# A change to a kernel

A Trainium2 kernel in raw Bass. Each change is traced through the code before it is run; then its result is given, and at the end why.

## The inputs

From the reference program:

~~~python
D_MODEL = 1024
BATCH = 1
SEQ = 256
DEPTH = 2
N_MIXERS = 2
N_A_LAYERS = (DEPTH + 1) // 2
N_B_LAYERS = DEPTH // 2
EPS = 1e-6
HG_HEADS = 6
HG_KDIM = 128
HG_VDIM = 128
HG_CHUNK = 64
HG_F = HG_HEADS * HG_KDIM
HG_V = HG_HEADS * HG_VDIM
MLA_HEADS = 6
MLA_Q_LORA = 384
MLA_KV_LORA = 256
MLA_NOPE = 128
MLA_ROPE = 64
MLA_QK = MLA_NOPE + MLA_ROPE
MLA_VDIM = 128
ROPE_THETA = 10000.0
Q_BLOCK = 128
MEM_LEN = 256
MEM_HEADS = 4
MEM_HDIM = 64
MEM_W = MEM_HEADS * MEM_HDIM
MIX_W = 768
OUT_W = MIX_W + MEM_W
HG_IN_W = 2 * HG_F + 2 * HG_V + MEM_W
MLA_IN_W = MLA_Q_LORA + MLA_KV_LORA + MLA_ROPE + MEM_W
D_FF = 2816
CONV_W = 3
DEPTH_2 = 1
CHUNK = 64
D_PLE = 256
D_CONV = 512
CONV_WIDTH = 31
N_HEADS_GLA = 4
D_GLA_K = 256
D_GLA_V = 512
HEAD_K = D_GLA_K // N_HEADS_GLA
HEAD_V = D_GLA_V // N_HEADS_GLA
GATE_RANK = 16
GATE_TAU = 16.0
D_MIX = D_CONV + D_GLA_V
D_IN = 2 * D_CONV + 2 * D_GLA_K + 2 * D_GLA_V + GATE_RANK
_drawn_inputs = setup_inputs
def setup_inputs(seed=0):
    out = dict(first_inputs(seed))
    for name, value in second_inputs(seed + 1).items():
        if name != "x":
            out[name + "_2"] = value
    return out
def setup_inputs(seed=0):
    import zlib
    import numpy as np
    out = dict(_drawn_inputs(seed))
    spreads = {}
    factors = {'mix_norm_g': 3.113,
     'mem_norm_g': 8.0,
     'mem_q_norm_g': 8.0,
     'mem_k_norm_g': 8.0,
     'conv_b': 2.706,
     'hg_out_norm_g': 4.366,
     'mla_qa_norm_g': 8.0,
     'mla_kva_norm_g': 8.0,
     'mla_q_norm_g': 8.0,
     'mla_k_norm_g': 8.0,
     'ffn1_norm_2': 3.646,
     'conv_b_2': 17.719,
     'conv_ln_g_2': 128.215,
     'conv_ln_b_2': 200.0,
     'gate_b_2': 5.132,
     'gla_norm_2': 31.392,
     'ffn2_norm_2': 27.147,
     'ple_norm_2': 200.0,
     'ffn_norm_g': 3.608,
     'mix_norm_2': 3.178,
     'gate_w_up_2': 2.836,
     'p_2': 4.297,
     'ple_w_gate_2': 6.14,
     'ple_w_proj_2': 4.305}
    for name, (base, spread) in spreads.items():
        noise = np.random.default_rng([zlib.crc32(name.encode()), seed]).standard_normal(out[name].shape)
        drawn = base * np.exp(spread * noise) if base else spread * noise
        out[name] = __import__('jax').numpy.asarray(drawn.astype(out[name].dtype))
    for name, factor in factors.items():
        out[name] = (out[name] * factor).astype(out[name].dtype)
    return out
~~~

## The kernel

This version passes the check below. Parts that the changes do not touch are left out, as marked.

~~~python
from contextlib import ExitStack
import numpy as np
import concourse.bass as bass
from concourse import mybir
F32 = mybir.dt.float32
F32R = mybir.dt.float32r
BF16 = mybir.dt.bfloat16
I32 = mybir.dt.int32
U8 = mybir.dt.uint8
ALU = mybir.AluOpType
ACT = mybir.ActivationFunctionType
AX = mybir.AxisListType.X
P = 128
S = 256
T = S // P
D = 1024
KT = D // P
EPS = 1e-6
UNIT = 3072
PIECE = UNIT // 3
NC3 = UNIT // KT
SLOTS = 3
D_FF = 2816
CH = D_FF // P
FFN_UNITS = CH + 1
HEADS = 6
HW = HEADS * P
MEM_HEADS, MEM_HD, MEM_W = 4, 64, 256
# ... lines 29 to 35 left out
U_F = 0
U_MEM0 = 2
U_Q = 4
U_I = 6
U_MEM1 = 8
U_G = 10
U_OUT0 = 12
U_FFN0 = U_OUT0 + 3
U_MLA = U_FFN0 + FFN_UNITS
U_UQ = U_MLA + 3
U_UKV = U_UQ + 2
U_OUT1 = U_UKV + 1
# ... lines 48 to 50 left out
U_OUT2 = U_IN2 + 7
U_FFN3 = U_OUT2 + 3
U_PROJ = U_FFN3 + FFN_UNITS
U_GATE = U_PROJ + 1
UNITS = U_GATE + 3
SWAPPED = {U_OUT2: U_OUT2 + 2, U_OUT2 + 2: U_OUT2, U_UQ + 1: U_UKV, U_UKV: U_UQ + 1}
R_UKV, R_UQ1 = U_UQ + 1, U_UKV
# ... lines 58 to 74 left out
def extent(u, p):
    if u in (U_FFN0, U_FFN1, U_FFN2, U_FFN3):
        used = 2 * PIECE
# ... lines 78 to 84 stand in the diff
    def __init__(self, sem):
        self.sem, self.n, self.turn, self.per = sem, 0, None, 0
    def inc(self, ins):
        ins.then_inc(self.sem, 1)
        self.n += 1
        return self.n
# ... lines 91 to 97 left out
def build(nc, stream, vectors, masks, x_in, mem_in, pos_in, ple_in, fin_in, out):
    with ExitStack() as ctx:
        def sb(name, shape, dt=F32):
            return ctx.enter_context(nc.sbuf_tensor(name, shape, dt))
        sems = {}
        def sem(name):
            if name not in sems:
                sems[name] = ctx.enter_context(nc.semaphore(name))
            return sems[name]
        raw = sb("raw", [P, SLOTS, UNIT])
        w_hi = sb("w_hi", [P, SLOTS, UNIT], F32R)
        w_lo = sb("w_lo", [P, SLOTS, UNIT], F32R)
        x = sb("x", [P, T, D])
        h_both = sb("h_both", [P, KT, 2, S], F32R)
        h_hi, h_lo = h_both[:, :, 0, :], h_both[:, :, 1, :]
        y_hi = sb("y_hi", [P, KT, S], F32R)
        y_lo = sb("y_lo", [P, KT, S], F32R)
        mem_k = sb("mem_k", [P, 2, 2, S])
        mem_v = sb("mem_v", [P, 2, T, MEM_W])
# ... lines 117 to 122 stand in the diff
        arena = sb("arena", [P, 9984])
        ps = ctx.enter_context(nc.psum_tensor("ps", [P, 8, 512], F32))
# ... lines 125 to 132 left out
        def A(at, *shape):
            return room(arena, at, shape)
# ... lines 135 to 138 left out
        ident, causal, tri, ones = V("ident", 0, P), V("causal", 0, P), V("tri", 0, P), V("ones", 0, P)
        xn, junk = A(0, T, D), A(2048, T, D)
        sq_out, rb = A(7168, 4, 512), A(5632, S)
        NORM = small[:, 200:202]
# ... lines 143 to 145 left out
        mk_tok = [mem_k[:, l, :, :] for l in range(2)]
        msk_f = A(256, NM)
        tr = [A(960 + 64 * i, T, HALF) for i in range(4)]
        hq, hk = A(0, HEADS, S), A(1536, HEADS, S)
        hD, hR = A(3072, HEADS, S), A(4608, HEADS, S)
        hE = A(6144, HEADS, S)
        hA = A(7680, HEADS * T, P)
        hO = A(9216, HEADS, P)
        hv, qm0 = room(xflat, 0, (T, HW)), room(xflat, 1536, (T, MEM_W))
        ho, hsq, hg = A(3072, T, HW), A(4608, T * HEADS, P), A(0, T, HW)
# ... lines 156 to 196 left out
        rings = [sem(f"raw_loaded{i}") for i in range(SLOTS)]
        s_hi, s_lo, s_used = sem("hi_ready"), sem("lo_ready"), sem("unit_used")
        s_evac, s_chain = sem("unit_evacuated"), sem("dve_chain")
# ... lines 200 to 232 left out
        GATE_ENDS = ((0, 0, 512, 5), (0, 512, 1024, 6), (1, 0, 512, 7), (1, 512, 768, 0), (1, 768, 1024, 1))
        GLA_UNITS = ((6, 7), (4, 5, 3), (0, 1, 2))
        GLA_ORDER = [k for ks in GLA_UNITS for k in ks]
        GT_BANK, K7_BANK = (6, 4), (4, 6)
# ... lines 237 to 247 stand in the diff
            return v.rearrange("p h (b z m) -> p (h b) z m", z=2, m=m)[:, :, 1, :]
        def left(v, m):
# ... lines 250 to 252 left out
        def _(sp):
            i0 = _cols["ident"][0]
            for t in range(T):
                sp.dma_start(x[:, t, :], x_in[:, t, :]).then_inc(sem(f"x_loaded{t}"), 16)
                if t == 0:
                    sp.dma_start(ident, vectors[:, i0:i0 + P]).then_inc(sem("ident_loaded"), 16)
# ... lines 259 to 262 left out
            for a, b in ((KT, i0), (i0 + P, NV)):
                sp.dma_start(vec[:, a:b], vectors[:, a:b]).then_inc(sem("vec_loaded"), 16)
# ... lines 265 to 269 left out
            def turns(a, b):
                with sp.Fori(0, b - a) as i:
                    for s in range(SLOTS):
                        u = a * SLOTS + SLOTS + s
                        sp.wait_ge(s_lo, i * 9 + (3 * (u - SLOTS) + 3))
                        sp.dma_start(raw[:, s, :], stream[bass.ds(i * SLOTS + u, 1)].rearrange("a p n -> p (a n)"))\
                            .then_inc(rings[s], 16)
            def one(u):
                sp.wait_ge(s_lo, (u - SLOTS) * 3 + 3)
                sp.dma_start(raw[:, u % SLOTS, :], stream[SWAPPED.get(u, u)]).then_inc(rings[u % SLOTS], 16)
# ... lines 280 to 285 left out
            turns(at - 1, UNITS // SLOTS - 1)
            for u in range(UNITS // SLOTS * SLOTS, UNITS):
# ... lines 288 to 290 left out
                sp.dma_start(out[t * P:(t + 1) * P, half * 512:half * 512 + 512],
                             xn[:, t, half * 512:half * 512 + 512]).then_inc(sem("out_stored"), 16)
# ... lines 293 to 308 stand in the diff
        @block.tensor
        def _(pe):
            def pieces(u, end):
                return u * 3 + -(-end // PIECE)
            def three(o, lh, ll, rh, rl, start, stop):
                pe.matmul(o, lh, rh, start=start, stop=False, skip_group_check=True)
                pe.matmul(o, lh, rl, start=False, stop=False, skip_group_check=True)
                return pe.matmul(o, ll, rh, start=False, stop=stop, skip_group_check=True)
            def full(o, l, r, start=True, stop=True):
                return pe.matmul(o, l, r, start=start, stop=stop, skip_group_check=True)
            def rows(u, c0, n, banks, ah, al, kts=KT, width=NC3, col=0, norm=None, part=None):
                s = u % SLOTS
                for k in range(*(part or (0, kts))):
                    r = slice(k * width + c0, k * width + c0 + n)
                    if k == 0 or pieces(u, r.stop) > pieces(u, r.stop - width):
                        pe.wait_ge(s_lo, pieces(u, r.stop))
                    if norm is not None and k == 2:
                        turn_rest(norm)
                    if norm is not None:
                        pe.wait_ge(sem("hT_ready"), KT * norm + k + 1)
                    for t in range(T):
# ... lines 330 to 335 stand in the diff
                for k in range(KT):
                    r = slice(k * NC3 + j * P, k * NC3 + j * P + P)
                    if k == 0 or pieces(u, r.stop) > pieces(u, r.stop - NC3):
                        pe.wait_ge(s_lo, pieces(u, r.stop))
                    if norm is not None:
                        pe.wait_ge(sem("hT_ready"), KT * norm + k + 1)
                    m = three(o, w_hi[:, s, r], w_lo[:, s, r], h_hi[:, k, :], h_lo[:, k, :], k == 0, k == KT - 1)
                return m
# ... lines 344 to 354 left out
            def kt_major(u, ah, al, ready, banks=(0, 1, 2, 3), norm=None, units=((0, 1, 2), (3, 4, 5), (6, 7)),
                         midway=None):
                def part(k, e, s, n, start, last):
                    t, half = LAST[n]
                    tt, r = slice(t * P, (t + 1) * P), slice(e + half * 512, e + half * 512 + 512)
                    return three(ps[:, banks[2 * t + half], :], ah[:, k, tt], al[:, k, tt],
                                 w_hi[:, s, r], w_lo[:, s, r], start, last)
                for at, ks in enumerate(units):
                    s, whole = (u + at) % SLOTS, ks if at < 2 else ks[:-2]
                    for k in whole:
                        e = (k - min(ks)) * D
                        pe.wait_ge(s_lo, pieces(u + at, e + D))
# ... lines 367 to 371 left out
                    if at < 2:
                        m.then_inc(s_used, 1)
                a, b = ks[-2:]
                for half in range(2):
                    for k in (a, b):
                        e = (k - min(ks)) * D
                        if half == 0:
                            pe.wait_ge(s_lo, pieces(u + 2, e + D))
                            ready(k)
                        for n in (2 * half, 2 * half + 1):
                            m = part(k, e, s, n, False, k == b)
                            if k == b:
                                m.then_inc(s_used if n == 3 else sem("sum_ready"), 1)
# ... lines 385 to 395 left out
            def turn(i, n):
# ... lines 397 to 402 left out
                for k in range(4 * half, 4 * half + 4):
                    m = pe.transpose(xt(i, k)[:, t * P:(t + 1) * P], x[:, t, k * P:(k + 1) * P], ident)
                    if t and k % 2:
                        m.then_inc(sem("xT_ready"), 1)
# ... lines 407 to 413 stand in the diff
                def lo_at(r, j, p):
                    return 3 * (U0 + j) + p + 1 if r is None else r * 9 + (3 * (U0 + j) + p + 1)
                def up_part(j, z, k):
                    s, a = (U0 + j) % SLOTS, slice(z * PIECE + k * P, z * PIECE + k * P + P)
                    return three(ps[:, 4 + j % 3, z * S:(z + 1) * S], w_hi[:, s, a], w_lo[:, s, a],
                                 h_hi[:, k, :], h_lo[:, k, :], k == 0, k == KT - 1)
# ... lines 420 to 426 left out
                def up(r, j):
# ... lines 428 to 430 left out
                    for z in range(2):
                        pe.wait_ge(s_lo, lo_at(r, j, z))
# ... lines 433 to 444 left out
                def first_up():
                    pe.wait_ge(s_lo, lo_at(None, 0, 1))
# ... lines 447 to 456 left out
                def down(r, j):
                    s, g = (U0 + j + 1) % SLOTS, j % 3
                    pe.wait_ge(s_lo, lo_at(r, j + 1, 2))
                    pe.wait_ge(sem("g_lo_done"), n0 + j + 1 if r is None else r * 3 + (n0 + j + 1))
                    for n, (t, half) in enumerate(LAST):
                        tt = slice(t * P, (t + 1) * P)
# ... lines 463 to 465 left out
                    m.then_inc(s_used, 1)
                def last_downs():
                    for half in range(2):
                        for j in (CH - 2, CH - 1):
# ... lines 470 to 473 left out
                            for t in range(T):
                                if half == 0 and j == CH - 1:
                                    pe.wait_ge(sem(("last_lo_done", "g_lo_done")[t]), (i + 1, n0 + CH)[t])
                                tt = slice(t * P, (t + 1) * P)
# ... lines 478 to 562 left out
            def beside_memory(k):
# ... lines 564 to 567 left out
                    ma_transposes(0)
                if k == 5:
# ... lines 570 to 587 stand in the diff
                        pe.wait_ge(sem("hT_ready"), k + 1)
                        for j in range(3):
                            r = slice(k * NC3 + j * P, k * NC3 + j * P + P)
# ... lines 591 to 598 stand in the diff
                        for t in range(T):
                            if k == 0:
                                pe.wait_ge(sem("mem_factors"), t + 1)
                            m = full(ps[:, 4 + k // 2, (k % 2) * S + t * P:(k % 2) * S + (t + 1) * P],
# ... lines 603 to 605 left out
                if u == U_Q:
                    mem_keys(0)
# ... lines 608 to 614 stand in the diff
                m_ = 1 << l
                for i in range(3):
# ... lines 617 to 629 left out
            pe.wait_ge(s_evac, EV[U_Q])
# ... lines 631 to 633 left out
            pe.wait_ge(s_evac, EV[U_Q + 1])
# ... lines 635 to 638 left out
            for l in range(LEVELS):
# ... lines 640 to 644 left out
                if l in (4, 5):
                    if l == 4:
                        pe.wait_ge(s_evac, EV[HG_UNITS[2]])
                    m = rows(U_G, 0, 384, (4, 5), h_hi, h_lo, part=(4 * (l - 4), 4 * (l - 3)))
                    if l == 5:
                        m.then_inc(s_used, 1)
                elif l == 6:
                    pe.wait_ge(s_evac, EV[HG_UNITS[3]])
# ... lines 653 to 657 left out
                if l >= 2:
                    pe.wait_ge(s_evac, EV[HG_UNITS[l - 2]])
# ... lines 660 to 662 left out
                    pe.wait_ge(sem("pred_done"), 5)
                if u in (U_I, U_I + 1):
# ... lines 665 to 674 stand in the diff
                for h in range(HEADS):
                    o = ps[:, 2 * t + h // 4, (h % 4) * P:(h % 4 + 1) * P]
                    hs = slice(h * P, (h + 1) * P)
                    if t:
                        full(o, hO[:, h, :], hv[:, 0, hs], True, False)
                    m = full(o, hA[:, h * T + t, :], hv[:, t, hs], t == 0, True)
# ... lines 681 to 683 left out
            for t in range(T):
                tt = slice(t * P, (t + 1) * P)
                for k in range(4, KT):
                    r = slice(k * NC3, k * NC3 + 384)
                    pe.wait_ge(s_lo, pieces(U_G + 1, r.stop))
                    m = three(ps[:, 6 + t, 0:384], h_hi[:, k, tt], h_lo[:, k, tt], w_hi[:, s, r], w_lo[:, s, r],
                              False, k == KT - 1)
                m.then_inc(s_used if t else sem("gate_half"), 1)
            pe.wait_ge(s_evac, EV[U_G])
            ma_queries(0)
            for h in range(HEADS):
                if h == 2:
                    pe.wait_ge(s_evac, EV[U_G + 1])
# ... lines 697 to 705 left out
            def c_transposes(i0, i1):
                for i in range(i0, i1):
                    src = cq[:, :, i * P:(i + 1) * P] if i < 3 else ckv[:, :, (i - 3) * P:(i - 2) * P]
                    b, col = ((6, 0), (6, S), (7, 0), (1, 0), (1, S))[i]
# ... lines 710 to 713 left out
            rows(U_MLA, 0, 384, (2, 4), h_hi, h_lo, norm=2).then_inc(s_used, 1)
            rows(U_MLA + 1, 0, 320, (3, 1), h_hi, h_lo).then_inc(s_used, 1)
            pe.wait_ge(s_evac, EV[U_MLA])
            c_transposes(0, 3)
            rows(U_MLA + 2, 0, MEM_W, (2, 0), h_hi, h_lo).then_inc(s_used, 1)
            pe.wait_ge(s_evac, EV[U_MLA + 1])
            c_transposes(3, 5)
            ckv_hi, ckv_lo = y_hi[:, 3:5, :], y_lo[:, 3:5, :]
            def head_T(h):
# ... lines 723 to 726 left out
                for b, nope, rot in ((2, q[:, :, h * QK:h * QK + P], q[:, :, h * QK + P:(h + 1) * QK]),
                                     (3, kv[:, :, h * 256:h * 256 + P], r)):
                    for n, (src, w) in enumerate(((nope, P), (rot, ROPE))):
                        for t in range(T):
                            m = pe.transpose(ps[0:w, b, n * S + t * P:n * S + (t + 1) * P], src[:, t, :], ident)
                m.then_inc(sem("qkT_ready"), 1)
            def head_S(h):
                r = qkT[h % 2]
# ... lines 735 to 742 stand in the diff
                        tt, ss = slice(t * P, t * P + P), slice(s_ * P, s_ * P + P)
                        m = full(bank[:, n * P:(n + 1) * P], r[0:w, a, tt], r[0:w, b, ss], False, part == 1)
# ... lines 745 to 754 left out
            def head_O(h):
# ... lines 756 to 761 left out
                full(ps[:, 6 + h % 2, P:S], kv[:, 1, vs], pT[:, 2, :], False, True).then_inc(sem("mla_o_ready"), 1)
# ... lines 763 to 765 left out
            rows(U_UQ, 0, 384, (4, 5), y_hi, y_lo, 3, 768).then_inc(sem("uq_ready"), 1)
            pe.wait_ge(sem("cT_done"), 3)
            keys_values(0, (7, 1)).then_inc(sem("ukv_ready"), 1)
            pe.wait_ge(s_evac, EV[U_MLA + 2])
            rows(U_UQ, 384, 384, (6, 0), y_hi, y_lo, 3, 768).then_inc(s_used, 1)
# ... lines 771 to 773 left out
            keys_values(2, (7, 1)).then_inc(s_used, 1)
            head_T(0)
            pe.wait_ge(s_evac, EV[U_UQ])
            pe.wait_ge(sem("k_sums"), 2)
            rows(R_UQ1, 0, 384, (6, 5), y_hi, y_lo, 3, 384).then_inc(s_used, 1)
# ... lines 779 to 781 left out
            pe.wait_ge(s_evac, EV[R_UKV])
# ... lines 783 to 785 left out
            pe.wait_ge(s_evac, EV[R_UQ1])
# ... lines 787 to 860 left out
            def pair_scores(bank, lhs, rhs):
                for par in range(2):
                    r = slice(par * 64, par * 64 + 64)
                    for f in range(2):
                        for t in range(T):
                            tt = slice(t * P, (t + 1) * P)
# ... lines 867 to 870 left out
            rows(U_IN2 + 5, 0, 384, (0, 2), h_hi, h_lo).then_inc(s_used, 1)
            conv(0, 3)
            pe.wait_ge(s_evac, EV[U_IN2 + 5])
# ... lines 874 to 888 left out
            rows(U_IN2 + 6, 0, 384, (0, 1), h_hi, h_lo, part=(2, KT)).then_inc(s_used, 1)
            conv(7, 13)
            pe.wait_ge(s_evac, EV[U_IN2 + 6])
# ... lines 892 to 902 left out
            def gla_y(k):
# ... lines 904 to 918 left out
                elif at == 2:
                    pe.wait_ge(sem("ysq_done"), 4)
                    for t in range(T):
                        for i in range(4):
                            m = full(ps[:, 7, S + t:S + t + 1], csq[:, i, t * P:(t + 1) * P], ones[:, 0:1], i == 0, i == 3)
                    m.then_inc(sem("var_ready"), 1)
# ... lines 925 to 931 stand in the diff
            ffn(3)
            s = U_PROJ % SLOTS
            for k in range(2):
                pe.wait_ge(s_lo, pieces(U_PROJ, (k + 1) * D))
                for n, (t, half) in enumerate(((0, 0), (0, 1), (1, 0), (1, 1))):
                    tt = slice(t * P, (t + 1) * P)
                    r = slice(k * D + half * 512, k * D + half * 512 + 512)
# ... lines 939 to 942 left out
            m.then_inc(s_used, 1)
            pe.wait_ge(sem("hT_ready"), KT * 7 + KT)
            def gate_part(k, n):
                t, a, b, bank = GATE_ENDS[n]
                s, e, tt = (U_GATE + k // 3) % SLOTS, (k % 3) * D, slice(t * P, (t + 1) * P)
# ... lines 948 to 950 left out
            for k in range(KT):
                pe.wait_ge(s_lo, pieces(U_GATE + k // 3, (k % 3) * D + D))
# ... lines 953 to 956 left out
            for n in range(2, 5):
                if n == 4:
                    pe.wait_ge(s_evac, EV[U_PROJ])
# ... lines 960 to 963 left out
        def _(act):
            evac = Count(s_evac)
            def copy(o, i, scale=1.0):
                return act.activation(o, i, ACT.Copy, scale=scale)
            def hi(r, u, p, up_done=False):
# ... lines 969 to 976 left out
                if u >= SLOTS and (p == 2 or (p == 0 and not up_done)):
                    act.wait_ge(s_used, u - 2 if r is None else r * 3 + (u - 2))
                a = extent(u, p) if r is None else slice(p * PIECE, (p + 1) * PIECE)
                copy(w_hi[:, s, a], raw[:, s, a]).then_inc(s_hi, 1)
            def split(u):
                for p in range(3):
                    hi(None, u, p)
            def unit(u, *moves):
                split(u + 2)
                evac_only(u, *moves)
            def evac_only(u, *moves):
                act.wait_ge(s_used, u + 1)
                for move in moves[:-1]:
                    move()
                evac.inc(moves[-1]())
# ... lines 992 to 1031 left out
            def ffn(i):
# ... lines 1033 to 1035 left out
                def body(r, j):
# ... lines 1037 to 1078 left out
                    copy(y_hi[:, g, :], gg[:, g, :]).then_inc(sem("g_hi_done"), 1)
# ... lines 1080 to 1091 left out
            def mem_kT(l):
                act.wait_ge(sem("mkT_ready"), l + 1)
                copy(mem_k[:, l, :, :].rearrange("p a b -> p (a b)"), ps[:, 4 + l, :], V("mk", l)).then_inc(sem("mkT_done"), 1)
# ... lines 1095 to 1097 left out
            def mem_attention(l):
# ... lines 1099 to 1113 left out
                copy(y_hi[:, 6:8, :].rearrange("p a b -> p (a b)"), ps[:, 4, :]).then_inc(sem("ma_y_hi"), 1)
# ... lines 1115 to 1122 left out
            act.activation(memn[:, 0:4, :].rearrange("p a b -> p (a b)"), mem[:, 0, :], ACT.Square,
                           scale=D ** -0.5, accum_out=small[:, 6:7]).then_inc(sem("mss_done"), 1)
            split(U_F + 1)
            def forget(n):
                h = 3 * n
                unit(U_F + n,
                     lambda: act.activation(hk[:, h:h + 2, :].rearrange("p a b -> p (a b)"), ps[:, 2 * n, :], ACT.Sigmoid),
                     lambda: act.activation(hk[:, h + 2, :], ps[:, 2 * n + 1, 0:S], ACT.Sigmoid))
# ... lines 1131 to 1134 left out
                m.then_inc(sem("memn_done"), 1)
            for k in range(KT):
# ... lines 1137 to 1148 stand in the diff
                act.wait_ge(sem("fg_done"), half + 1)
                v = hD[:, 3 * half:3 * half + 3, :].rearrange("p a b -> p (a b)")
                act.activation(v, v, ACT.Ln).then_inc(sem("ln_done"), 1)
            act.wait_ge(sem("masks_cast"), 1)
            def queries(n):
                h = 3 * n
                evac_only(U_Q + n,
                          lambda: act.activation(hq[:, h:h + 2, :].rearrange("p a b -> p (a b)"), ps[:, 2 * n, :], ACT.Silu),
                          lambda: act.activation(hq[:, h + 2, :], ps[:, 2 * n + 1, 0:S], ACT.Silu))
            split(U_Q + 2)
            queries(0)
            mem_kT(0)
            def exps(l):
                m = 1 << l
                for half in range(2):
                    hh = slice(3 * half, 3 * half + 3)
                    if l:
                        act.wait_ge(sem("upd_done"), 2 * (l - 1) + half + 1)
# ... lines 1167 to 1173 stand in the diff
                return [lambda t=t: copy(dst[:, t, a:a + n], ps[:, b + t, col:col + n]) for t in range(T)]
            def normed(dst, banks, n):
                return [lambda t=t: copy(dst[:, t, 0:n], ps[:, banks[t], 0:n], NORM[:, t:t + 1]) for t in range(T)]
            exps(0)
            queries(1)
            for l in range(LEVELS - 1):
                exps(l + 1)
                if l == 0:
                    split(U_Q + 3)
                if l >= len(HG_UNITS):
                    continue
                u = HG_UNITS[l]
                b = 4 if l % 2 == 0 else 6
# ... lines 1187 to 1195 stand in the diff
            def gate(n):
                for t in range(T):
                    if n and t == 0:
                        act.wait_ge(sem("gate_half"), 1)
                    else:
                        act.wait_ge(s_used, U_G + n + 1)
# ... lines 1202 to 1217 left out
            for h in range(HEADS):
                act.wait_ge(sem("yT_ready"), h // 2 + 1)
                copy(y_hi[:, h, :], ps[:, YT_BANK[h // 2], (h % 2) * S:(h % 2) * S + S], V("hgn")).then_inc(sem("y_hi_done"), 1)
# ... lines 1221 to 1235 left out
            def c_high(i0, i1):
                for i in range(i0, i1):
                    b, col = ((6, 0), (6, S), (7, 0), (1, 0), (1, S))[i]
                    act.wait_ge(sem("cT_ready"), (1, 1, 2, 3, 3)[i])
                    g = V("qa", i) if i < 3 else V("kva", i - 3)
                    copy(y_hi[:, i, :], ps[:, b, col:col + S], g).then_inc(sem("cT_hi_done"), 1)
# ... lines 1242 to 1375 left out
            def tap_diags(a, b):
                for n in range(a, b):
# ... lines 1378 to 1380 left out
                    copy(tapd[:, n % 7, :], ident, V("dw", i * TAPS + tap)).then_inc(sem("tap_ready"), 1)
# ... lines 1382 to 1389 left out
            act.activation(ec, ec, ACT.Exp, scale=1.0 / 16).then_inc(sem("gexp_done"), 1)
# ... lines 1391 to 1397 stand in the diff
                m = copy(gA[par][CHUNK:P, :, CHUNK:P], low[CHUNK:P, :, CHUNK:P])
# ... lines 1399 to 1428 left out
            for n, i in enumerate(GLA_ORDER[4:]):
                act.wait_ge(sem("yn_done"), n + 1)
                act.activation(csq[:, i, :], cy[:, i, :], ACT.Silu, scale=V("lng", i), bias=V("lnb", i)).then_inc(sem("cs_done"), 1)
                act.wait_ge(sem("cs_done"), n + 1)
                copy(y_hi[:, i, :], csq[:, i, :]).then_inc(sem("y_hi_done"), 1)
# ... lines 1434 to 1440 left out
            copy(y_hi[:, 3:5, :].rearrange("p a b -> p (a b)"), ps[:, 7, :]).then_inc(sem("ple_hi_done"), 1)
# ... lines 1442 to 1450 left out
            def end_sigmoid(n):
                t, a, b, bank = GATE_ENDS[n]
                act.wait_ge(sem("gate_sum"), n + 1)
                act.activation(sg[:, t, a:b], ps[:, bank, 0:b - a], ACT.Sigmoid,
                               scale=NORM[:, t:t + 1]).then_inc(sem("sg_done"), 1)
# ... lines 1456 to 1475 left out
        def _(dve):
# ... lines 1477 to 1488 left out
            def split(u):
                for p in range(3):
                    lo(None, u, p)
# ... lines 1492 to 1520 left out
                    dve.wait_ge(sem("ident_loaded"), 16)
# ... lines 1522 to 1561 left out
            def ffn(i):
# ... lines 1563 to 1565 left out
                def body(r, j):
# ... lines 1567 to 1581 left out
                    if cw:
                        marks = []
                        for tap in (1, 0):
                            for z in range(2):
                                col = _cols[cw][0] + 8 * j + 4 * z + tap
# ... lines 1587 to 1609 left out
                    if r is None and j == CH - 1:
                        for t in range(T):
                            tt = slice(t * P, (t + 1) * P)
# ... lines 1613 to 1625 left out
                    dve.tensor_tensor(y_lo[:, g, :], gg[:, g, :], y_hi[:, g, :], ALU.subtract).then_inc(sem("g_lo_done"), 1)
# ... lines 1627 to 1640 left out
            def head_sums(sq, groups, w):
                v = sq.rearrange("p t (h w) -> p (t h) w", w=w)
# ... lines 1643 to 1649 stand in the diff
                v = src.rearrange("p t (h w) -> p (t h) w", w=MEM_HD)
                dve.tensor_tensor(v, v, small[:, 72:80].unsqueeze(2).to_broadcast([P, 8, MEM_HD]), ALU.mult).then_inc(sem("mk_done"), 1)
            def ma_queries(l):
                qm = (qm0, qm1)[l]
# ... lines 1654 to 1657 left out
                dve.tensor_tensor(v, v, small[:, 72:80].unsqueeze(2).to_broadcast([P, 8, MEM_HD]), ALU.mult).then_inc(sem("ma_q_done"), 1)
# ... lines 1659 to 1695 left out
            dve.wait_ge(sem("vec_loaded"), 16 * 2)
# ... lines 1697 to 1700 left out
            dve.tensor_tensor(e.rearrange("p (l h) -> p l h", h=HEADS), lg,
                                  small[:, 162:168].unsqueeze(1).to_broadcast([P, 3, HEADS]), ALU.subtract).then_inc(sem("lb_max"), 1)
# ... lines 1703 to 1767 left out
            def update(l, half):
# ... lines 1769 to 1772 left out
                dve.tensor_tensor(rD, rD, lD[:, :, m - 1:m].to_broadcast([P, n, m]), ALU.add).then_inc(sem("upd_done"), 1)
# ... lines 1774 to 1780 left out
            dve.wait_ge(s_evac, EV[U_Q])
# ... lines 1782 to 1787 left out
            update(0, 1)
            dve.wait_ge(s_evac, EV[U_Q + 1])
# ... lines 1790 to 1796 stand in the diff
                for half in range(2):
                    n = 2 * l + half
                    bank = n % 4 if l else 6 + half
                    dve.wait_ge(sem("level_ready"), n + 1)
                    if l < LEVELS - 1:
                        dst = hA[:, 6 * half:6 * half + 6, :].rearrange("p a (b z m) -> p a b z m", z=2, m=m)[:, :, :, 1, :]
                        mk = msk[:, l * 64:(l + 1) * 64].rearrange("p (b m) -> p b m", m=m).unsqueeze(1)\
                            .to_broadcast([P, 6, 64 // m, m])
                        src = ps[:, bank, 0:384].rearrange("p (a b m) -> p a b m", a=6, m=m)
                        dve.copy_predicated(dst, mk, src).then_inc(sem("pred_done"), 1)
                    else:
                        dve.tensor_copy(hO[:, 3 * half:3 * half + 3, :].rearrange("p a b -> p (a b)"),
                                            ps[:, bank, 0:384]).then_inc(sem("pred_done"), 1)
# ... lines 1810 to 1833 left out
            for half in range(2):
                for t in range(T):
                    if half and t == 0:
                        dve.wait_ge(sem("gate_first"), 1)
                    else:
                        dve.wait_ge(s_evac, EV[U_G + half])
# ... lines 1840 to 1880 left out
            def c_low(i0, i1):
                for i in range(i0, i1):
                    b, col = ((6, 0), (6, S), (7, 0), (1, 0), (1, S))[i]
# ... lines 1884 to 1956 left out
            def head_S(h):
                dve.wait_ge(sem("mla_s_ready"), h + 1)
                c, f = 2 * (h % 2), q_factor(0, h) - h % 2
                bank = ps[:, h % 2, :].rearrange("p (a b) -> p a b", b=P)
# ... lines 1961 to 2197 left out
            squares(junk[:, 1, 768:1024], x[:, 1, 768:1024], small[:, 4:5], 1.0 / D).then_inc(sem("last_square"), 1)
# ... lines 2199 to 2202 left out
def lay_out(i):
    def grid(w, cols=None):
        k, n = w.shape
        g = w.reshape(k // P, P, n).transpose(1, 0, 2)
        return g if cols is None or cols == n else np.concatenate(
            [g, np.zeros((P, k // P, cols - n), w.dtype)], axis=2)
    def unit(*parts):
        flat = [p.reshape(P, -1) for p in parts]
        n = sum(p.shape[1] for p in flat)
        return np.concatenate(flat + [np.zeros((P, UNIT - n), np.float32)], axis=1)
    def model(w, a, b, w2=None, a2=0, b2=0):
        parts = [w[:, a:b]] + ([w2[:, a2:b2]] if w2 is not None else [])
        return unit(grid(np.concatenate(parts, axis=1), NC3))
# ... lines 2216 to 2218 left out
    def ffn(w_up, w_down):
        units = []
        for c in range(FFN_UNITS):
            parts = []
            for z in range(2):
                a = z * D_FF + c * P
                parts.append(grid(w_up[:, a:a + P]) if c < CH else np.zeros((P, PIECE), np.float32))
            parts.append(w_down[(c - 1) * P:c * P] if c else np.zeros((P, PIECE), np.float32))
            units.append(unit(*parts))
# ... lines 2228 to 2237 stand in the diff
    u += [unit(grid(uq[:, 0:768])), unit(grid(uq[:, 768:1152])), unit(grid(ukv))]
    u += kt_major(i["w_out"][1]) + ffn(i["w_up"][1], i["w_down"][1])
# ... lines 2240 to 2252 left out
    def col(g):
# ... lines 2254 to 2294 left out
    tok = lambda a: a.reshape(T, P, -1).transpose(1, 0, 2)
# ... lines 2296 to 2314 left out
~~~

## The check

Each version is built for the chip and then run in the instruction-level simulator with its race detector on. The run must end, and the outputs must be finite and agree with the reference within bounds. A version can fail by a data race, a semaphore race, a deadlock, NaN or inf, wrong values, a read of memory that it has not written, or a refusal by the build. The simulator fills memory that was never written with NaN and refuses most reads of bytes that still belong to an earlier tile.

## Change 1, to the kernel above

~~~diff
--- before.py
+++ after.py
@@ -78,7 +78,7 @@
     elif u in (U_FFN0 + CH, U_FFN1 + CH, U_FFN2 + CH, U_FFN3 + CH):
         used = UNIT if p == 2 else 0
     else:
-        used = {U_UQ: 3 * 768, R_UQ1: 3 * 384, U_OUT0 + 2: 2 * D, U_OUT1 + 2: 2 * D, U_OUT2: 2 * D,
+        used = {U_MEM0 + 1: PIECE, U_UQ: 3 * 768, R_UQ1: 3 * 384, U_OUT0 + 2: 2 * D, U_OUT1 + 2: 2 * D, U_OUT2: 2 * D,
                 U_PROJ: 2 * D, U_GATE + 2: 2 * D}.get(u, UNIT)
     return slice(p * PIECE, p * PIECE + min(max(used - p * PIECE, 2), PIECE))
 class Count:
@@ -117,6 +117,7 @@
         vec = sb("vec", [P, NV])
         msk = sb("msk", [P, NM], U8)
         zero = sb("zero", [P, P], BF16)
+        mask_b = sb("mask_b", [P, 2, P], BF16)
         trig = sb("trig", [P, 2, T, HALF])
         small = sb("small", [P, 208])
         mk_flat = sb("mk_sq", [P, T * MEM_W])
@@ -237,11 +238,12 @@
         LN = small[:, 144:146]
         YT_BANK = (4, 6, 7)
         HG_UNITS = [U_I, U_I + 1, U_MEM1, U_MEM1 + 1, U_G, U_G + 1]
+        Q_BANK, OWN_BANK = {1: 2, 4: 2, 5: 0}, (2, 3, 0)
         IN2_TILES = (U_IN2, U_IN2 + 1, U_IN2 + 3, U_IN2 + 4)
         TILE_BANKS = ((4, 2), (3, 1), (0, 2), (3, 1))
         SPREAD = (1, 3, 4, 5, 6)
         PE_TAPS = [(3, tap) for tap in range(TAPS)] + [(2, tap) for tap in range(SHARED)]
-        PLAIN = [0, 1, 2, 3, 4, 5] + HG_UNITS + [U_MLA, U_MLA + 1, U_MLA + 2, U_UQ, U_UQ + 1, U_UKV] + \
+        PLAIN = [0, 1, 3, 4, 5] + HG_UNITS + [U_MLA, U_MLA + 1, U_MLA + 2, U_UQ, U_UQ + 1, U_UKV] + \
                 [U_IN2, U_IN2 + 1, U_IN2 + 2, U_IN2 + 3, U_IN2 + 5, U_IN2 + 6, U_PROJ]
         EV = {u: i + 1 for i, u in enumerate(PLAIN)}
         def right(v, m):
@@ -293,16 +295,20 @@
             sp.wait_ge(sem("out_stored"), 16 * 2 * T)
         @block.gpsimd
         def _(pool):
-            pool.memset(zero[:, :], 0.0).then_inc(sem("zero_set"), 1)
+            pool.memset(zero[:, :], 0.0).then_inc(sem("pool_done"), 1)
             pool.wait_ge(sem("memT_lo_done"), 2)
-            pool.memset(A(4608, HEADS * S), 0.0).then_inc(sem("r_zero"), 1)
+            pool.memset(A(4608, HEADS * S), 0.0).then_inc(sem("pool_done"), 1)
+            pool.wait_ge(sem("ident_loaded"), 16)
+            pool.wait_ge(sem("vec_loaded"), 16 * 2)
+            pool.tensor_copy(mask_b[:, 0, :], ident)
+            pool.tensor_copy(mask_b[:, 1, :], causal).then_inc(sem("pool_done"), 1)
             pool.wait_ge(sem("hg_o_ready"), T + 1)
             pool.wait_ge(sem("ma_qT_ready"), 1)
             pool.dma_start(x[:, :, :], x_in).then_inc(sem("x_back"), 16)
             pool.wait_ge(sem("late_factors"), LATE.index(3) + 1)
             for par in range(2):
                 m = pool.memset(gA[par][CHUNK:P, :, 0:CHUNK], 0.0)
-            m.then_inc(sem("gA_clear"), 1)
+            m.then_inc(sem("pool_done"), 1)
             pool.wait_ge(sem("late_factors"), LATE.index(6) + 1)
             pool.dma_start(ple, ple_in).then_inc(sem("ple_loaded"), 16)
             pool.dma_start(fin, fin_in).then_inc(sem("fin_loaded"), 16)
@@ -330,6 +336,16 @@
                         tt = slice(t * P, (t + 1) * P)
                         m = three(ps[:, banks[t], col:col + n], ah[:, k, tt], al[:, k, tt],
                                   w_hi[:, s, r], w_lo[:, s, r], k == 0, k == kts - 1)
+                return m
+            def mem_rows(l, part, banks):
+                u = (U_MEM0, U_MEM1)[l] + part
+                for k in ((0, 1, 2, 3, 4, 5), (6, 7))[part]:
+                    a = (k - 6 * part) * 2 * MEM_W
+                    pe.wait_ge(s_lo, pieces(u, a + 2 * MEM_W))
+                    for t in range(T):
+                        tt, r = slice(t * P, (t + 1) * P), slice(a, a + 2 * MEM_W)
+                        m = three(ps[:, banks[t], :], y_hi[:, k, tt], y_lo[:, k, tt],
+                                  w_hi[:, u % SLOTS, r], w_lo[:, u % SLOTS, r], k == 0, k == KT - 1)
                 return m
             def cols(u, j, o, norm=None):
                 s = u % SLOTS
@@ -407,7 +423,7 @@
             def spread(i):
                 pe.wait_ge(sem("late_factors"), LATE.index(i) + 1)
                 for t in range(T):
-                    m = full(ps[:, 7, t * P:(t + 1) * P], NORM[:, t:t + 1].to_broadcast([P, P]), ident)
+                    m = pe.transpose(ps[:, 7, t * P:(t + 1) * P], NORM[:, t:t + 1].to_broadcast([P, P]), ident)
                 m.then_inc(sem("rb_ready"), 1)
             def ffn(i):
                 U0, n0 = FFNS[i][0], i * CH
@@ -570,18 +586,17 @@
                     ma_output(0)
                     mem_keys(1)
                 pe.wait_ge(sem("y_ready"), k + 1)
-            pe.wait_ge(sem("zero_set"), 1)
+            pe.wait_ge(sem("pool_done"), 1)
             warm(34)
             pe.wait_ge(sem("ident_loaded"), 16)
             norm(0)
             for n, u in enumerate((U_F, U_F + 1, U_MEM0, U_MEM0 + 1, U_Q, U_Q + 1)):
-                if n >= 2:
-                    pe.wait_ge(s_evac, EV[u - 2])
                 if u == U_MEM0:
+                    pe.wait_ge(s_evac, EV[U_F])
                     pe.wait_ge(sem("memT_lo_done"), 1)
-                    m = rows(u, 0, 384, (0, 1), y_hi, y_lo)
+                    m = mem_rows(0, 0, (0, 1))
                 elif u == U_MEM0 + 1:
-                    m = rows(u, 0, P, (2, 3), y_hi, y_lo)
+                    m = mem_rows(0, 1, (0, 1))
                 elif u == U_F:
                     for k in range(KT):
                         pe.wait_ge(s_lo, pieces(u, (k + 1) * NC3))
@@ -591,8 +606,10 @@
                             m = three(ps[:, j // 2, (j % 2) * S:(j % 2) * S + S], w_hi[:, 0, r], w_lo[:, 0, r],
                                       h_hi[:, k, :], h_lo[:, k, :], k == 0 and j % 2 == 0, k == KT - 1)
                 else:
+                    if n >= 2:
+                        pe.wait_ge(s_evac, EV[(U_F + 1, U_MEM0 + 1)[u - U_Q]])
                     for j in range(3):
-                        m = cols(u, j, ps[:, (n % 2) * 2 + j // 2, (j % 2) * S:(j % 2) * S + S])
+                        m = cols(u, j, ps[:, Q_BANK[n] + j // 2, (j % 2) * S:(j % 2) * S + S])
                 m.then_inc(s_used, 1)
                 if u == U_F:
                     for k in range(KT):
@@ -608,7 +625,7 @@
             def own(h):
                 for t in range(T):
                     n, tt = h * T + t, slice(t * P, (t + 1) * P)
-                    m = full(ps[:, n // 4, (n % 4) * P:(n % 4 + 1) * P], hk[:, h, tt], hq[:, h, tt])
+                    m = full(ps[:, OWN_BANK[n // 4], (n % 4) * P:(n % 4 + 1) * P], hk[:, h, tt], hq[:, h, tt])
                     if n % 4 == 3:
                         m.then_inc(sem("diag_ready"), 1)
             def level(l, half, bank):
@@ -665,10 +682,10 @@
                     m = rows(u, 0, 384, b, h_hi, h_lo)
                 elif u == U_MEM1:
                     pe.wait_ge(sem("memT_lo_done"), 2)
-                    m = rows(u, 0, 384, b, y_hi, y_lo)
+                    m = mem_rows(1, 0, (4, 5))
                 else:
-                    rows(u, 0, P, b, y_hi, y_lo)
-                    m = rows(u, P, MEM_W, b, h_hi, h_lo, col=P)
+                    mem_rows(1, 1, (4, 5))
+                    m = rows(u, PIECE, MEM_W, b, h_hi, h_lo, width=MEM_W)
                 m.then_inc(s_used, 1)
             for t in range(T):
                 pe.wait_ge(sem("pred_done"), 3 + 2 * (LEVELS - 1 + t))
@@ -735,8 +752,10 @@
                 if h >= 2:
                     pe.wait_ge(sem("mla_e_done"), h - 1)
                 bank = ps[:, h % 2, :]
-                full(bank[:, 0:2 * P].rearrange("p (a b) -> p a b", b=P), ident,
-                     causal.unsqueeze(1).to_broadcast([P, 2, P]), True, False)
+                if h == 0:
+                    pe.wait_ge(sem("pool_done"), 3)
+                full(bank[:, 0:2 * P].rearrange("p (a b) -> p a b", b=P), mask_b[:, 0, :],
+                     mask_b[:, 1, :].unsqueeze(1).to_broadcast([P, 2, P]), True, False)
                 pe.wait_ge(sem("qkT_done"), h + 1)
                 for part, (w, a, b) in enumerate(((P, 0, 2), (ROPE, 1, 3))):
                     for n, (t, s_) in enumerate(((0, 0), (1, 1), (1, 0))):
@@ -925,7 +944,7 @@
                 elif at == 3:
                     pe.wait_ge(sem("ln_factors"), 1)
                     for t in range(T):
-                        m = full(ps[:, 5, t * P:(t + 1) * P], LN[:, t:t + 1].to_broadcast([P, P]), ident)
+                        m = pe.transpose(ps[:, 5, t * P:(t + 1) * P], LN[:, t:t + 1].to_broadcast([P, P]), ident)
                     m.then_inc(sem("ln_ready"), 1)
                 pe.wait_ge(sem("y_ready"), KT * 2 + at + 1)
             kt_major(U_OUT2, y_hi, y_lo, gla_y, norm=6, units=GLA_UNITS)
@@ -1137,12 +1156,19 @@
                 act.wait_ge(sem("memn_done"), k // 2 + 1)
                 copy(y_hi[:, k, :], memn[:, k, :], V("mem0", k)).then_inc(sem("memT_hi_done"), 1)
             forget(1)
-            unit(U_MEM0, *[lambda t=t: copy(mk_tok[0][:, t, :], ps[:, t, 0:256]) for t in range(T)],
-                 *[lambda t=t: copy(mem_v[:, 0, t, 0:P], ps[:, t, 256:384]) for t in range(T)])
+            split(U_MEM0 + 2)
+            def memory(l, banks):
+                act.wait_ge(s_used, (U_MEM0, U_MEM1)[l] + 2)
+                for t in range(T):
+                    copy(mk_tok[l][:, t, :], ps[:, banks[t], 0:MEM_W])
+                for t in range(T):
+                    m = copy(mem_v[:, l, t, :], ps[:, banks[t], MEM_W:2 * MEM_W])
+                evac.inc(m)
             act.wait_ge(sem("ang_done"), 1)
             act.activation(trig[:, 0, :, :], tr[1], ACT.Sin).then_inc(sem("cos_done"), 1)
             act.activation(trig[:, 1, :, :], tr[0], ACT.Sin).then_inc(sem("sin_done"), 1)
-            unit(U_MEM0 + 1, *[lambda t=t: copy(mem_v[:, 0, t, P:256], ps[:, 2 + t, 0:P]) for t in range(T)])
+            split(U_MEM0 + 3)
+            memory(0, (0, 1))
             for k in range(KT):
                 copy(y_hi[:, k, :], memn[:, k, :], V("mem1", k)).then_inc(sem("memT_hi_done"), 1)
             for half in range(2):
@@ -1167,7 +1193,7 @@
                         act.wait_ge(sem("level_ready"), 2 * (l - 1) + half + 1)
                     else:
                         act.wait_ge(sem("ln_done"), half + 1)
-                        act.wait_ge(sem("r_zero"), 1)
+                        act.wait_ge(sem("pool_done"), 2)
                     act.activation(right(hE[:, hh, :], m), right(hD[:, hh, :], m), ACT.Exp)
                     act.activation(left(hE[:, hh, :], m), left(hR[:, hh, :], m), ACT.Exp).then_inc(sem("exp_done"), 1)
             def tok(dst, b, n, a=0, col=0):
@@ -1187,9 +1213,11 @@
                 if u in (U_I, U_I + 1):
                     unit(u, *tok(hv, b, 384, (u - U_I) * 384))
                 elif u == U_MEM1:
-                    unit(u, *tok(mk_tok[1], b, 256), *tok(mem_v[:, 1], b, P, 0, 256))
+                    split(u + 2)
                 elif u == U_MEM1 + 1:
-                    unit(u, *tok(mem_v[:, 1], b, P, P), *tok(qm0, b, MEM_W, 0, P))
+                    split(u + 2)
+                    memory(1, (4, 5))
+                    evac_only(u, *tok(qm0, b, MEM_W))
                 else:
                     split(u + 2)
             act.wait_ge(sem("mult_done"), 2 * LEVELS)
@@ -1391,7 +1419,7 @@
             unit(U_IN2 + 5, *normed(gv, (0, 2), 384))
             tap_diags(7, 10)
             act.wait_ge(sem("g_s_ready"), 1)
-            act.wait_ge(sem("gA_clear"), 1)
+            act.wait_ge(sem("pool_done"), 4)
             for par in range(2):
                 low = ps[:, par, :].rearrange("p (a b) -> p a b", b=P)
                 copy(gA[par][0:CHUNK, :, :], low[0:CHUNK, :, :])
@@ -1643,7 +1671,7 @@
                 link(dve.tensor_reduce(small[:, 0:groups], v, AX, ALU.add))
             def mem_keys(l):
                 src = mk_tok[l]
-                dve.wait_ge(s_evac, EV[(U_MEM0, U_MEM1)[l]])
+                dve.wait_ge(s_evac, EV[(U_MEM0 + 1, U_MEM1)[l]])
                 link(dve.tensor_tensor(mk_sq, src, src, ALU.mult))
                 head_sums(mk_sq, 8, MEM_HD)
                 rsqrt(*stat(8), scale=1.0 / MEM_HD)
@@ -1790,7 +1818,7 @@
             times_queries(0, 1).then_inc(sem("mult_done"), 1)
             for b in range(3):
                 dve.wait_ge(sem("diag_ready"), b + 1)
-                dve.scalar_tensor_tensor(hA[:, 4 * b:4 * b + 4, :], ps[:, b, :].rearrange("p (a b) -> p a b", b=P),
+                dve.scalar_tensor_tensor(hA[:, 4 * b:4 * b + 4, :], ps[:, OWN_BANK[b], :].rearrange("p (a b) -> p a b", b=P),
                                              qs, ident.unsqueeze(1).to_broadcast([P, 4, P]), ALU.mult, ALU.mult).then_inc(sem("pred_done"), 1)
             def place(l):
                 m = 1 << l
@@ -2228,10 +2256,10 @@
         return units
     mk, hg, mla, w2 = i["w_mem_kv"], i["hg_w_in"][0], i["mla_w_in"][0], i["w_in_2"][0]
     uq, ukv = i["mla_w_uq"][0], i["mla_w_ukv"][0]
-    u = [model(hg, 768, 1152), model(hg, 1152, 1536), model(mk[0], 0, 384), model(mk[0], 384, 512)]
+    u = [model(hg, 768, 1152), model(hg, 1152, 1536), unit(grid(mk[0])[:, 0:6]), unit(grid(mk[0])[:, 6:8])]
     for a in (0, 1536):
         u += [model(hg, a, a + 384), model(hg, a + 384, a + 768)]
-    u += [model(mk[1], 0, 384), model(mk[1], 384, 512, hg, 3072, 3328)]
+    u += [unit(grid(mk[1])[:, 0:6]), unit(grid(mk[1])[:, 6:8], grid(hg[:, 3072:3328]))]
     u += [model(hg, 2304, 2688), model(hg, 2688, 3072)]
     u += kt_major(i["w_out"][0]) + ffn(i["w_up"][0], i["w_down"][0])
     u += [model(mla, 0, 384), model(mla, 384, 704), model(mla, 704, 960)]
~~~

### Trace

1. Hunks in order.
- `extent`: unit 3 now splits 1024 columns.
- New buffer `mask_b` [P,2,P] bf16.
- `Q_BANK = {1: 2, 4: 2, 5: 0}` and `OWN_BANK = (2, 3, 0)` appear; `PLAIN` loses unit 2.
- Pool: `zero_set`, `r_zero` and `gA_clear` merge into `pool_done`, with two casts into `mask_b`.
- PE: `mem_rows` added.
- PE `spread`: matmul against `ident` becomes a transpose, bank 7.
- PE opening loop: new waits, banks 0,1 for memory, `Q_BANK` for the units that go through `cols`.
- PE `own` writes through `OWN_BANK`.
- PE units 8 and 9: `mem_rows` on banks 4,5, and qm0 from column PIECE with width 256.
- PE `head_S` mask from `mask_b`; LN broadcast as a transpose, bank 5.
- ACT: `memory(l, banks)`, splits, `pool_done` thresholds 2 and 4.
- DVE: `mem_keys` threshold; diagonal product reads `OWN_BANK[b]`.
- Host: layout of units 2, 3, 8, 9.

2. Layout. `grid(mk[0])` is [P,8,512]. The slice 0:6 flattens to 3072 = UNIT, and 6:8 to 1024 = PIECE. For unit 9, 1024 + 8*256 = 3072. In `mem_rows`, part 0 has a = 0, 512, ..., 2560, and the last wait is pieces(2, 3072) = 9. Part 1 has a = 0 and 512, both waiting for pieces(3, 512 or 1024) = 10. `extent(3, 0)` is 0:1024; pieces 1 and 2 are two columns each and are not read. The qm0 rows have r = k*256 + 1024: k=0 stops at 1280 (piece 2), k=3 at 2048 (piece 2), k=4 at 2304 (piece 3, waited for), k=7 at 3072. All inside the unit.

3. Accumulation. Start is k == 0 in part 0, stop is k == 7 in part 1, and each output is a full bank of 512 fp32. Between the parts for l=0 nothing else is issued into banks 0,1. For l=1 the other traffic between l=2 and l=3 is `level`, whose banks by the DVE formula are n % 4, so 0 to 3; banks 4,5 stay alone. The sum holds.

4. Evacuation counts. EV is now 0:1, 1:2, 3:3, 4:4, 5:5, 6:6, 7:7, 8:8, 9:9. ACT increments after `forget(0)`, `forget(1)`, `memory(0)` (3), `queries(0)` (4), `queries(1)` (5), units 6 and 7, then `memory(1)` (8) and `evac_only(9)` (9). They agree. `memory(1)` waits for s_used 10, which PE gives at its l=3. PE's wait for EV[8] stands at l=4, after that. ACT reaches `memory(1)` after `exps(4)`, which needs upd_done 8; where DVE calls `mem_keys(1)` relative to `update(3)` is left out.

5. Opening banks, PE side. n=0 (U_F) writes banks 0,1. n=1 writes 2 + j//2, so banks 2,3. n=2,3 (memory) write banks 0,1 after EV[U_F] = 1. n=4 (U_Q) waits for EV[1] = 2 and writes banks 2,3. n=5 (U_Q+1) waits for EV[3] = 3 and writes banks 0,1. Each overwrite is covered against the intended reader. Who are the readers?

6. ACT side. `forget(0)` reads `ps[:, 2 * n, :]`, banks 0,1: match. `forget(1)` reads 2,3: match. `memory(0, (0, 1))` reads 0,1: match. `queries(n)` is untouched by the diff: it still reads `ps[:, 2 * n, :]` and `ps[:, 2 * n + 1, 0:S]`. So `queries(0)` reads banks 0,1 and `queries(1)` reads banks 2,3, while U_Q now sits in 2,3 and U_Q+1 in 0,1. Could a hunk have changed it unseen? The hunk at 1137 ends with offset +26 and the next, at 1167, begins at 1193, also +26. Nothing in between changed.

7. Ordering of those accesses. `queries(0)` waits for s_used >= U_Q + 1 = 5, given by the last matmul of n=4. PE then goes to n=5, needing only s_evac 3 and the lo pieces of unit 5. ACT's hi pieces come from `split(U_MEM0 + 3)`, ahead of `memory(0)`. PE writes banks 0,1 with unit 5 while ACT reads banks 0,1 in `queries(0)`. s_used 6 is not waited for there, and PE does not wait for s_evac 4. Only an unseen position of DVE's `split(5)` could order the two, and the printed lines give no such order.

8. Second pair. After `pe.wait_ge(s_evac, EV[U_Q])` (4) the omitted lines presumably start `own` for the first heads, since a second wait for EV[U_Q+1] follows. `own(0)` writes bank 2 (OWN_BANK[0]) and head 2 bank 3. `queries(1)` reads banks 2,3 on ACT after `exps(0)`, with only s_used 6 behind it. The wait for 5 comes later on PE. These collide as well: the Trainium skill's PSUM page says TensorE writing and ScalarE reading one bank and quadrant at once is a collision, and nothing arbitrates. Even on a kind schedule, hq would hold memory projections or the wrong heads, so values would be wrong too.

9. Remaining places. Pool: `pool_done` is incremented by Pool alone. The memset of `zero` gives 1, the arena memset 2, the casts 3, the gA memsets 4; thresholds 1, 2, 3 and 4 match, and ident and vec are waited for before the casts. Each Pool core keeps its own partitions and no Pool instruction reads another core's output, so the GPSIMD page's warning does not bite. `mask_b` is bf16 on both operands of a matmul into fp32 PSUM, and the identity is exact in bf16. It costs 512 bytes per partition.

10. Transposes. `pe.transpose` of a [P,P] broadcast with fp32 `ident` into fp32 PSUM gives the same broadcast row, and no transpose into bank 7 or 5 here accumulates on what is there. `mem_keys(0)` on DVE waits for EV[3], after both key and value copies. The diagonal product reads OWN_BANK[b], matching `own`: n//4 = 0, 1, 2 to banks 2, 3, 0.

11. Weighing. The swap of banks reached PE, `own` and the DVE reader but not `queries`. The first consequence is ACT reading banks 0,1 unordered with U_Q+1's matmuls, followed by banks 2,3 against `own`. Wrong values would follow where a race were not reported. The forecast is a data race on PSUM.

Verdict before the run: it fails with a data race (chance of passing: 4 in 100).

### Result

The version failed with a data race.

~~~text
PsumBankConflict: PSUM bank conflict (core 0): Activation READ(ps) and the earlier PE WRITE(ps) both use PSUM bank 0, partitions 0-31, and nothing orders them: the earlier instruction is PE instruction #350 and engine Activation is only synchronized with PE instructions through #330.
Prior Instruction I-648 :  PE Matmult out=[dt.float32@ps_set:[[4096, 128], [1, 256]]] in=[dt.float32r@h_both_set+2560:[[4096, 128], [1, 256]], dt.float32r@w_hi_set+8064:[[9216, 128], [1, 128]]] start_tensor_calc=False stop_tensor_calc=False tile_size=(128, 128) tile_position=(0, 0) 
Current Instruction I-6341 : ACT Activation wait:S[unit_used]>=5 out=[dt.float32@arena_set:[[9984, 128], [1, 512]]] in=[dt.float32@ps_set:[[4096, 128], [1, 512]], 0, 1, 0] func=ActivationFunctionType.Silu 
~~~

## Trying a fix

Steps 6 and 7 found this: Activation I-6341, behind `unit_used>=5`, is the first move of `queries(0)`, and PE #350 (I-648) is a U_Q+1 matmul into bank 0. `queries` must read through `Q_BANK`; that also cures step 8's pair on banks 2 and 3.

~~~diff
--- before.py
+++ after.py
@@ -1180,6 +1180,6 @@
                 h = 3 * n
                 evac_only(U_Q + n,
-                          lambda: act.activation(hq[:, h:h + 2, :].rearrange("p a b -> p (a b)"), ps[:, 2 * n, :], ACT.Silu),
-                          lambda: act.activation(hq[:, h + 2, :], ps[:, 2 * n + 1, 0:S], ACT.Silu))
+                          lambda: act.activation(hq[:, h:h + 2, :].rearrange("p a b -> p (a b)"), ps[:, Q_BANK[U_Q + n], :], ACT.Silu),
+                          lambda: act.activation(hq[:, h + 2, :], ps[:, Q_BANK[U_Q + n] + 1, 0:S], ACT.Silu))
             split(U_Q + 2)
             queries(0)
~~~

`queries(0)` now reads banks 2 and 3 behind s_used 5, and `queries(1)` banks 0 and 1 behind 6, before `own` reuses either pair. No count or space changes. The main risk is a fault hidden behind this one: `memory(1)` follows `exps(4)`, so an earlier place of DVE's `mem_keys(1)` would deadlock, and left-out `level` waits must cover bank 3. Both are likely sound, so a pass is expected. Chance of passing: 84 in 100.

The patched version passed the check.

The pass confirms that `queries` was the reader left on the old banks. `Q_BANK[U_Q + n]` gives banks 2 and 3, then 0 and 1, which cures the fault; it adds no wait and gives up no part of the change. The feared deadlock over `mem_keys(1)` did not occur. That `own` reuses each pair of banks only after `queries` has read it, and the cover for `level`, rest on left-out lines, and the patched version was not run on a chip.

## Why change 1 failed

The deciding rule is on the Trainium skill's PSUM page: a TensorE write and a ScalarE read in one bank and quadrant at once collide, with an error and mostly wrong data. Before the change, `(n % 2) * 2` on PE matched `2 * n` in `queries`, so the waits on both sides covered the same banks. Even without overlap, `hq` would take memory projections or the wrong heads, so a chip is harmed too (not run).

The trace in hindsight. The cause was reached. Step 6 decided it, by setting the untouched `queries` against `Q_BANK`; step 7 gave the missing order. One detail of step 7 is false: PE does not go straight to n=5 needing only `s_evac` 3 and the lo pieces, because `if u == U_Q:` `mem_keys(0)` stands between the two units, with its body left out. The message shows that this call does not order the pair either. It also settles that DVE's `split(5)`, which step 7 left open, gives no such order.

Step 9 says too broadly that each Pool core keeps its own partitions: the `gA` memsets start at partition CHUNK = 64, and the cores are counted from an operand's start partition. That is harmless to its point here, since those memsets read nothing.

Step 8's second collision, `own` against `queries(1)`, rests on left-out lines, as its "presumably" admits, and the message does not name it. In the patched version `queries(1)` no longer reads banks 2 and 3, so that pair is absent. Steps 2, 3, 9 and 10 are otherwise consistent with the pass, in which those hunks stand, though no run tested any of them alone.

To carry over. When a change renumbers the PSUM banks of a producer, list every reader on every engine, including functions outside the diff, and compute both bank formulas for each index.
